# A change to a kernel

A Trainium2 kernel in raw Bass. Each change is traced through the code before it is run; then its result is given, and at the end why.

## The inputs

From the reference program:

~~~python
D_MODEL = 2048
BATCH = 1
SEQ = 256
DEPTH = 2
GRID_W = 64
CTX_LEN = 256
HEAD_DIM = 128
A_Q_HEADS = 8
A_KV_HEADS = 2
B_Q_HEADS = 8
B_KV_HEADS = 2
WINDOW = 128
ATTN_BLOCK = 128
ROPE_THETA = 10000.0
AXIS_DIM = HEAD_DIM // 2
Q_WIDTH = (A_Q_HEADS + B_Q_HEADS) * HEAD_DIM
KV_WIDTH = (A_KV_HEADS + B_KV_HEADS) * HEAD_DIM
ATTN_IN_WIDTH = Q_WIDTH + 2 * KV_WIDTH
HYENA_ORDER = 2
HYENA_IN_WIDTH = (HYENA_ORDER + 1) * D_MODEL
SHORT_CONV = 3
FILTER_EMB = 33
FILTER_HIDDEN = 64
DECAY_TARGET = 1e-2
FAST_DECAY_PCT = 0.3
SLOW_DECAY_PCT = 1.5
MAX_DECAY = math.log(DECAY_TARGET) / FAST_DECAY_PCT
MIN_DECAY = math.log(DECAY_TARGET) / SLOW_DECAY_PCT
D_FF = 4 * D_MODEL
N_MOD = 6
N_ATTN_LAYERS = (DEPTH + 1) // 2
N_HYENA_LAYERS = DEPTH // 2
EPS = 1e-6
kernel_name = 'hybrid_swa_axial_hyena_dit_block'
_drawn_inputs = setup_inputs
def setup_inputs(seed: int = 0) -> dict:
    key = jax.random.key(seed)
    ks = iter(jax.random.split(key, 40))
    def nrm(shape, scale):
        return scale * jax.random.normal(next(ks), shape, jnp.float32)
    D = D_MODEL
    NA = N_ATTN_LAYERS
    NH = N_HYENA_LAYERS
    return {
        'x': nrm((BATCH, SEQ, D), 1.0),
        'c': nrm((BATCH, D), 1.0),
        'ctx': nrm((BATCH, CTX_LEN, D), 1.0),
        'c_ctx': nrm((D,), 1.0),
        'mod_w': nrm((DEPTH, D, N_MOD * D), 0.5 * D ** -0.5),
        'mod_b': nrm((DEPTH, N_MOD * D), 0.01),
        'norm_mix_g': 1.0 + nrm((DEPTH, D), 0.02),
        'norm_mlp_g': 1.0 + nrm((DEPTH, D), 0.02),
        'attn_w_in': nrm((NA, D, ATTN_IN_WIDTH), D ** -0.5),
        'attn_w_out': nrm((NA, Q_WIDTH, D), Q_WIDTH ** -0.5),
        'attn_sink': nrm((NA, A_Q_HEADS), 1.0),
        'attn_q_norm': 1.0 + nrm((NA, HEAD_DIM), 0.02),
        'attn_k_norm': 1.0 + nrm((NA, HEAD_DIM), 0.02),
        'hy_w_in': nrm((NH, D, HYENA_IN_WIDTH), D ** -0.5),
        'hy_b_in': nrm((NH, HYENA_IN_WIDTH), 0.01),
        'hy_conv_w': nrm((NH, SHORT_CONV, HYENA_IN_WIDTH), SHORT_CONV ** -0.5),
        'hy_conv_b': nrm((NH, HYENA_IN_WIDTH), 0.01),
        'hy_f_w1': nrm((NH, FILTER_EMB, FILTER_HIDDEN), FILTER_EMB ** -0.5),
        'hy_f_b1': nrm((NH, FILTER_HIDDEN), 0.1),
        'hy_f_freq1': 1.0 + nrm((NH, FILTER_HIDDEN), 0.02),
        'hy_f_w2': nrm((NH, FILTER_HIDDEN, FILTER_HIDDEN), FILTER_HIDDEN ** -0.5),
        'hy_f_b2': nrm((NH, FILTER_HIDDEN), 0.1),
        'hy_f_freq2': 1.0 + nrm((NH, FILTER_HIDDEN), 0.02),
        'hy_f_w3': nrm((NH, FILTER_HIDDEN, HYENA_ORDER * D), FILTER_HIDDEN ** -0.5),
        'hy_skip': nrm((NH, HYENA_ORDER, D), 0.5),
        'hy_w_out': nrm((NH, D, D), D ** -0.5),
        'hy_b_out': nrm((NH, D), 0.01),
        'mlp_w1': nrm((DEPTH, D, D_FF), D ** -0.5),
        'mlp_w2': nrm((DEPTH, D_FF, D), D_FF ** -0.5),
        'final_g': 1.0 + nrm((D,), 0.02),
    }
def setup_inputs(seed=0):
    import zlib
    import numpy as np
    out = dict(_drawn_inputs(seed))
    spreads = {}
    factors = {'norm_mix_g': 2.884,
     'norm_mlp_g': 4.523,
     'attn_sink': 64.0,
     'attn_q_norm': 8.0,
     'attn_k_norm': 8.0,
     'hy_b_in': 12.164,
     'hy_conv_b': 12.977,
     'hy_f_freq1': 4.704,
     'hy_f_freq2': 5.087,
     'hy_b_out': 200.0,
     'final_g': 24.79}
    for name, (base, spread) in spreads.items():
        noise = np.random.default_rng([zlib.crc32(name.encode()), seed]).standard_normal(out[name].shape)
        drawn = base * np.exp(spread * noise) if base else spread * noise
        out[name] = jnp.asarray(drawn.astype(out[name].dtype))
    for name, factor in factors.items():
        out[name] = (out[name] * factor).astype(out[name].dtype)
    return out
~~~

## The kernel

This version passes the check below. Parts that the changes do not touch are left out, as marked.

~~~python
import math
from contextlib import ExitStack
import numpy as np
import concourse.bass as bass
from concourse import mybir
P = 128
D = 2048
TOK = 256
KB = D // P
D_FF = 4 * D
GRID_W = 64
HEAD = 128
THETA = 10000.0
WINDOW = 128
EPS = 1e-6
# ... lines 16 to 27 left out
UNIT_KB = 4
UNIT_COLS = 256
SLAB = 1024
RING = 4
# ... lines 32 to 38 left out
AX = mybir.AxisListType
ds = bass.ds
# ... lines 41 to 48 left out
IDENT, SWAP, N_CONST = 0, P, 2 * P
# ... lines 50 to 53 left out
    ident = np.eye(P, dtype=f32)
# ... lines 55 to 86 left out
def build(nc, a):
    stack = ExitStack()
    def sem(name):
        return stack.enter_context(nc.semaphore(name))
    def sb(name, shape, dt=F32, scope=None):
        return (scope or stack).enter_context(nc.sbuf_tensor(name, shape, dt))
    with stack:
# ... lines 94 to 100 left out
        gain = sb("gain", [P, 2 * KB])
        gate_bias = sb("gate_bias", [P, KB])
        ones = sb("ones", [P, P])
        mod_part = sb("mod_part", [P, 2, SLAB // P])
        neg_sink = sb("neg_sink", [P, HEADS])
# ... lines 106 to 111 stand in the diff
        raw = sb("raw", [P, RING, UNIT_KB, UNIT_COLS])
        w_hi = sb("w_hi", [P, RING, UNIT_KB, UNIT_COLS], F32R)
# ... lines 114 to 121 left out
        with ExitStack() as early:
# ... lines 123 to 134 left out
            sum_sq = sb("sum_sq", [P, 4, 2 * TOK], scope=s)
            fwd0 = sb("fwd0", [P, 2, 2 * NFREQ], scope=s)
        lat = sb("lat", [P, KB, 2 * TOK], F32R)
        alt = sb("alt", [P, KB, 2 * TOK], F32R)
# ... lines 139 to 148 stand in the diff
            q = sb("q", [P, 8, TOK], scope=s)
            rope = sb("rope", [P, N_ROPE], scope=s)
# ... lines 151 to 161 left out
        ps = stack.enter_context(nc.psum_tensor("ps", [P, 8, 512], F32))
        ps_all = ps[:].rearrange("p b n -> p (b n)")
        spec_dram = nc.dram_tensor("spec_dram", (8, P, 4, 512), F32, kind="Internal").ap()
        ident = const[:, IDENT:IDENT + P]
# ... lines 166 to 168 left out
        def vec(name, i=0, n=1):
            return vecs[:, ds(VECS[name] + i, n)]
# ... lines 171 to 180 left out
        lo_copied, psum_free = sem("lo_copied"), sem("psum_free")
# ... lines 182 to 184 left out
        rows_copied, start_turned, start_summed = sem("rows_copied"), sem("start_turned"), sem("start_summed")
        sq_summed, stat_summed = sem("sq_summed"), sem("stat_summed")
        mod_cols, mod_ready, mod_summed = sem("mod_cols"), sem("mod_ready"), sem("mod_summed")
        started = sem("started")
        silu_exp, silu_v = sem("silu_exp"), sem("silu_v")
# ... lines 190 to 195 stand in the diff
        hid_mm, hid_v, hid_sin = sem("hid_mm"), sem("hid_v"), sem("hid_sin")
        taps_mm, taps_ready = sem("taps_mm"), sem("taps_ready")
        spec_mm, spec_copied, spec_stored = sem("spec_mm"), sem("spec_copied"), sem("spec_stored")
# ... lines 199 to 212 left out
        stored = [sem(f"stored{c}") for c in range(4)]
        T_Q0, T_K, T_V, T_Q, T_OUT, T_MLP0 = 1, 2, 3, 4, 7, 11
        T_HY = T_MLP0 + 32
        T_HOUT = T_HY + 12
        T_MLP1 = T_HOUT + 4
        M_KV, M_ATT = 0, 8
        M_OUT = M_ATT + 8
        M_MLP0 = M_OUT + 8
        M_HY = M_MLP0 + 36
        M_HOUT = M_HY + 16
        M_END = M_HOUT + 4
        FIN_KV, FIN_ATT, FIN_OUT, FIN_MLP0 = 1, 2, 3, 4
        FIN_HY = FIN_MLP0 + 8
        FIN_HOUT = FIN_HY + 4
# ... lines 227 to 266 left out
        def pe_unit(e, T, n, g, j, tile, ready=None, ctx_tile=None):
# ... lines 268 to 288 left out
        def pe_iter(e, T, tile, ready, ctx_tile=None, stats=None, before=None):
# ... lines 290 to 316 left out
        def pe_call(e, T, n, tile, ready, k=None):
# ... lines 318 to 320 left out
        def pe_finish(e, sl_count, fin, n_acc):
            e.wait_ge(slabs_used, 4 * sl_count + 4)
            e.wait_ge(mod_ready, fin + 1)
            for h in range(n_acc):
                for b in range(half):
# ... lines 326 to 339 stand in the diff
            e.activation(w_hi[:, n % RING], raw[:, n % RING], ACT.Copy).then_inc(hi_ready, 1)
        def dve_split(e, T, n):
            e.wait_ge(hi_ready, 8 * T + n + 1)
            e.tensor_tensor(w_lo[:, n % RING], raw[:, n % RING], w_hi[:, n % RING].bitcast(F32),
                            ALU.subtract).then_inc(split_ready, 1)
# ... lines 345 to 354 left out
        def dve_finish(e, fin, dests):
            e.wait_ge(mod_cols, fin + 1)
            for h in range(len(dests)):
                ins = e.tensor_reduce(mod_part[:, h], ps[:, 4 + 2 * h:6 + 2 * h, :].rearrange("p a (b k) -> p (a b) k", k=P),
                                      AX.X, ALU.add)
            ins.then_inc(mod_summed, 1)
            e.wait_ge(mod_summed, fin + 1)
            for h, at in enumerate(dests):
                ins = e.tensor_tensor(mod[:, ds(at, half)], mod_part[:, h], vec("mod_b", at, half), ALU.add)
            ins.then_inc(mod_ready, 1)
            e.wait_ge(mod_ready, fin + 2)
        def dve_close(e, fin, dests, bank):
            e.wait_ge(mod_cols, fin + 1)
            for h, at in enumerate(dests):
                ins = e.tensor_tensor(mod[:, ds(at, half)], ps[:, bank, h * half:(h + 1) * half], vec("mod_b", at, half),
                                      ALU.add)
            ins.then_inc(mod_ready, 1)
            e.sem_inc(mod_summed, 1)
            e.wait_ge(mod_ready, fin + 2)
# ... lines 374 to 379 left out
            def act_head(self, e, T, g):
                self.act_wait(e, T, g)
                e.activation(lo_sum[:, g], self.bank(g, 1), ACT.Copy).then_inc(lo_copied, 1)
# ... lines 383 to 389 left out
            def act_head(self, e, T, g):
                self.act_wait(e, T, g)
                e.activation(lo_sum[:, g], self.bank(g, 1), ACT.Copy, scale=QSCALE).then_inc(lo_copied, 1)
            def dve_head(self, e, T, g):
                e.wait_ge(lo_copied, 2 * T + g + 1)
                if self.i >= 2:
                    e.wait_ge(scores, 8 * (self.i - 1))
                h = 4 * (self.i % 2) + 2 * g
                e.scalar_tensor_tensor(q[:, h:h + 2, :], self.bank(g, 0), QSCALE, lo_sum[:, g],
                                       ALU.mult, ALU.add).then_inc(psum_free, 1)
# ... lines 400 to 402 left out
            def act_head(self, e, T, g):
                self.act_wait(e, T, g)
                e.activation(lo_sum[:, g], self.bank(g, 1), ACT.Copy)
                e.activation(sum_sb[:, g], self.ctx_bank(g, 1), ACT.Copy).then_inc(lo_copied, 1)
            def dve_head(self, e, T, g):
                e.wait_ge(lo_copied, 2 * T + g + 1)
                d = kt[:, 2 * g:2 * g + 2, :]
                e.tensor_tensor(d[:, :, 0:TOK], self.bank(g, 0), lo_sum[:, g], ALU.add)
                e.tensor_tensor(d[:, :, TOK:2 * TOK], self.ctx_bank(g, 0), sum_sb[:, g],
                                ALU.add).then_inc(psum_free, 1)
        class Values(Readout):
            def act_head(self, e, T, g):
                if g == 1:
                    e.wait_ge(units_done, 8 * T + 8)
                    for tb in (0, 2):
                        e.activation(v[:, tb], ps[:, V_BANKS[tb], :], ACT.Copy).then_inc(lo_copied, 1)
            def dve_head(self, e, T, g):
                if g == 1:
                    for tb in (1, 3):
                        e.wait_ge(lo_copied, 2 * T + tb // 2 + 1)
                        e.tensor_scalar(v[:, tb], ps[:, V_BANKS[tb], :], 1.0, None, ALU.mult).then_inc(psum_free, 1)
# ... lines 424 to 427 left out
            def act_head(self, e, T, g):
                self.act_wait(e, T, g)
                e.wait_ge(mod_ready, self.ready)
                for fb in range(2):
                    f = 4 * self.i + 2 * g + fb
                    bias = gate_bias[:, ds(f, 1)] if self.bias else 0.0
                    ins = e.activation(lo_sum[:, g, fb], ps[:, 2 * g + fb, TOK:2 * TOK], ACT.Identity,
                                       bias=bias, scale=mod[:, ds(self.gate + f, 1)])
                ins.then_inc(lo_copied, 1)
# ... lines 437 to 454 left out
            def dve_head(self, e, T, g):
                e.wait_ge(lo_copied, 2 * T + g + 1)
                e.tensor_tensor(sum_sb[:, g], self.bank(g, 0), lo_sum[:, g], ALU.add).then_inc(psum_free, 1)
                e.wait_ge(psum_free, 2 * T + g + 1)
                e.scalar_tensor_tensor(sum_sb[:, g], sum_sb[:, g], 0.0, sum_sb[:, g],
                                       ALU.max, ALU.mult).then_inc(squared, 1)
# ... lines 461 to 468 left out
        class ShortConv(Readout):
            def __init__(self, part, col, n):
                self.part, self.col, self.n = part, col, n
            def act_head(self, e, T, g):
                self.act_wait(e, T, g)
                for fb in range(2):
                    ins = e.activation(lo_sum[:, g, fb], ps[:, 2 * g + fb, TOK:2 * TOK], ACT.Identity,
                                       bias=vec("b_in", self.col + 2 * g + fb))
                ins.then_inc(lo_copied, 1)
            def dve_head(self, e, T, g):
                e.wait_ge(lo_copied, 2 * T + g + 1)
                e.tensor_tensor(sum_sb[:, g], self.bank(g, 0), lo_sum[:, g], ALU.add).then_inc(psum_free, 1)
# ... lines 481 to 487 left out
            def dve_tail(self, e, T, g):
                e.wait_ge(centred, self.n + g + 1)
                for side in range(2):
                    for fb in range(2):
# ... lines 492 to 494 left out
                        ins = e.scalar_tensor_tensor(to, fr, vec("conv_w", 6 * KB * side + self.col + 2 * g + fb), to,
# ... lines 496 to 508 stand in the diff
                    after_unit(n)
                if n == 0 and prev:
# ... lines 511 to 515 left out
                if n == 7:
                    cur.act_head(e, T, 0)
        def act_flush(e, T, r):
# ... lines 519 to 535 stand in the diff
                    prev.dve_tail(e, T - 1, 0)
# ... lines 537 to 546 left out
                if n == 7:
                    cur.dve_head(e, T, 0)
        def dve_flush(e, T, r):
# ... lines 550 to 583 stand in the diff
            A, R, Y, Tm = (t[:, 0:n] for t in temps)
            e.tensor_scalar(A, sums, scale, eps, ALU.mult, ALU.add).then_inc(rs_v, 1)
            e.wait_ge(rs_v, 6 * r + 1)
            e.reciprocal(R, A).then_inc(rs_v, 1)
            e.wait_ge(rs_root, r + 1)
            e.tensor_tensor(Tm, Y, Y, ALU.mult).then_inc(rs_v, 1)
            e.wait_ge(rs_v, 6 * r + 3)
            e.tensor_tensor(Tm, Tm, A, ALU.mult).then_inc(rs_v, 1)
            e.wait_ge(rs_v, 6 * r + 4)
            e.tensor_scalar(Tm, Tm, -0.5, 1.5, ALU.mult, ALU.add).then_inc(rs_v, 1)
            e.wait_ge(rs_v, 6 * r + 5)
            e.tensor_tensor(out, Y, Tm, ALU.mult).then_inc(rs_v, 1)
            e.wait_ge(rs_v, 6 * r + 6)
        def act_root(e, r, n, temps=(rs_a, rs_r, rs_y, rs_t)):
            e.wait_ge(rs_v, 6 * r + 2)
# ... lines 599 to 631 stand in the diff
        def mods(layer, s_):
            return mod[:, (layer * N_MOD + s_) * KB:(layer * N_MOD + s_ + 1) * KB]
        NORM_X = (0, x, gain[:, 0:KB], mods(0, 0), lat)
        NORM_CTX = (1, xc, gain[:, KB:2 * KB], mod_ctx[:, 0:KB], alt)
        NORM_MLP = ((2, x, gain[:, 0:KB], mods(0, 3), lat), (4, x, gain[:, 0:KB], mods(1, 3), lat))
        NORM_HY = (3, x, gain[:, 0:KB], mods(1, 0), lat)
# ... lines 638 to 656 left out
        SL_KV = Slabs(0, [4, 5], 16, M_KV)
# ... lines 658 to 666 left out
        def mod_col(layer, half_):
            return layer * N_MOD * KB + half_ * HB
        G1, G2, G3, G4 = (2 * KB, 5 * KB, 8 * KB, 11 * KB)
        OUT_0, OUT_M0, OUT_H, OUT_M1 = 0, 8, 40, 48
        w_ff = D_FF // D
        block = stack.enter_context(nc.Block())
        @block.sync
        def _(e):
# ... lines 675 to 748 left out
            def mlp(layer, T, q_, sl_up, sl_down):
                sp_call(e, T, 4, a[f"mlp_w1_{layer}"], 0, q_ * D, sl_up)
                sp_call(e, T + 4, 4, a[f"mlp_w2_{layer}"], q_ * D, 0, sl_down)
# ... lines 752 to 765 left out
            sp_call(e, T_HOUT, 4, a["hy_w_out"], 0, 0, SL_HOUT)
            mlp(1, T_MLP1, 0, None, None)
# ... lines 768 to 775 stand in the diff
        def _(e):
            e.sem_inc(units_done, 8)
            e.sem_inc(taps_mm, 4)
            e.sem_inc(mod_cols, 1)
# ... lines 780 to 797 left out
            with e.Fori(0, 2) as cc:
                for par in range(2):
# ... lines 800 to 828 left out
                    e.wait_ge(rows_copied, c + 1)
# ... lines 830 to 834 left out
                    for b in range(half):
                        mm = e.transpose(ps[:, 0, 2 * b:2 * b + 2], rows[:, b * P:(b + 1) * P], ident[0:2, 0:2])
# ... lines 837 to 845 stand in the diff
            def under_values(n):
                if n == 1:
                    e.wait_ge(psum_free, 2 * (T_K + 1))
                if n in (1, 2):
                    pr = n - 1
                    e.wait_ge(b_scaled, 1 + pr)
                    for h in range(2):
                        mm = e.matmul(ps[:, 6 + pr, h * TOK:(h + 1) * TOK], swap,
# ... lines 854 to 931 left out
            woven_unit(31)
# ... lines 933 to 940 stand in the diff
                with e.Fori(0, 4) as i:
                    pe_iter(e, T + i, lat, lambda j: (norm_ready, (9, 17)[layer] + j))
                if layer == 0 and first:
                    pe_finish(e, M_MLP0 + 8, FIN_MLP0, 2)
# ... lines 945 to 953 stand in the diff
            with e.Fori(1, w_ff - 1) as q_:
                mlp_q(0, q_)
            mlp_q(0, w_ff - 1, 3)
            with e.Fori(0, 4) as c:
                def turn(o, hf):
                    if o == 0:
                        e.wait_ge(tapped, 4 * (3 * c + 1))
                        e.wait_ge(mod_ready, FIN_HY + c + 1)
# ... lines 962 to 1003 left out
                e.wait_ge(psum_free, 2 * (T_HY + 3 * c + 2) + 1)
# ... lines 1005 to 1010 left out
                invert(1, 0)
# ... lines 1012 to 1019 stand in the diff
        @block.scalar
        def _(e):
# ... lines 1022 to 1025 left out
            e.activation(silu_e[:], vec("c", 0, 2 * KB), ACT.Exp, scale=-1.0).then_inc(silu_exp, 1)
# ... lines 1027 to 1030 left out
            with e.Fori(0, 4) as c:
                for o in range(2):
# ... lines 1033 to 1042 left out
                    e.dma_start(spec_dram[ds(2 * c + o, 1)].rearrange("a p f c -> (a p) f c"), spec[:]
                                ).then_inc(spec_stored, 16)
                    if o == 0:
                        e.wait_ge(sq_summed, 2 * c + 2)
                        for k, (src, landed) in enumerate(((x, in_x), (xc, in_ctx))):
# ... lines 1048 to 1058 stand in the diff
                    for h in range(2):
                        e.activation(k_sq[:, 2 * h:2 * h + 2, :].rearrange("p a t -> p (a t)"), kt[:, 2 + h, :],
                                     ACT.Square).then_inc(k_squared, 1)
# ... lines 1062 to 1094 left out
            for s_ in range(-4, STEPS):
# ... lines 1096 to 1104 left out
                if s_ in (7, 15, 23):
                    Queries(s_ // 8 + 1).act_head(e, T_Q + s_ // 8, 1)
# ... lines 1107 to 1115 stand in the diff
                    return Gated((G2, G4)[layer], 3, (OUT_M0, OUT_M1)[layer] + 8 * (q_ - 1))
# ... lines 1117 to 1125 stand in the diff
                if n in (2, 3):
                    first.act_head(e, T_OUT, n - 2)
                if n == 5:
                    act_stats(e, 2, 0, T_OUT)
# ... lines 1130 to 1142 stand in the diff
                    e.activation(z_tok[:, hf].rearrange("p a n -> p (a n)"), ps[:, 4 - 2 * o + hf, :],
                                 ACT.Copy).then_inc(tok_ready, 1)
                def under_last(n):
                    if n == 1:
                        copy_turned(0, 0)
# ... lines 1148 to 1156 stand in the diff
                    prev = cur
                act_flush(e, T_HY + 3 * c + 2, prev)
                for hf in range(2):
                    copy_turned(1, hf)
# ... lines 1161 to 1176 stand in the diff
            e.sem_inc(psum_free, 2)
            e.sem_inc(slabs_used, 4)
            for j in range(START_RING):
                e.sem_inc(start_free[j], 1)
            e.sem_inc(mod_ready, 1)
# ... lines 1182 to 1214 left out
            with e.Fori(0, 2) as cc:
                for par in range(2):
# ... lines 1217 to 1244 left out
                    for w in range(2):
                        ins = e.tensor_reduce(mod_part[:, w], ps[:, 4 + 2 * w:6 + 2 * w, :].rearrange(
                            "p a (b k) -> p (a b) k", k=P), AX.X, ALU.add)
                    ins.then_inc(silu_v, 1)
                    e.wait_ge(silu_v, 4 + c)
                    e.tensor_tensor(start_part[:, :, ds(half * c, half)], mod_part[:],
                                    ps[:, 0, 0:2 * half].rearrange("p (b w) -> p w b", w=2), ALU.add).then_inc(start_summed, 1)
            e.wait_ge(start_summed, 5)
            for w, dst in enumerate((mod, mod_ctx)):
# ... lines 1254 to 1266 stand in the diff
            def rotate_keys(dst, bank, n):
                e.tensor_tensor(k_sin, ps[:, bank, :].rearrange("p (a t) -> p a t", a=2), sin_b, ALU.mult)
                e.tensor_tensor(dst, dst, cos_b, ALU.mult).then_inc(k_v, 1)
                e.wait_ge(k_v, n + 1)
                e.tensor_tensor(dst, dst, k_sin, ALU.add).then_inc(k_v, 1)
# ... lines 1272 to 1363 left out
            for n in range(2, 8):
# ... lines 1365 to 1369 left out
                if n == 7:
# ... lines 1371 to 1397 stand in the diff
                    e.wait_ge(z_spec, m + 1)
# ... lines 1399 to 1412 left out
                def skip(o, hf):
                    for fb in range(2 * hf, 2 * hf + 2):
                        ins = e.tensor_scalar(u[:, 0, fb], u[:, 0, fb], vec("skip", o * KB + 4 * c + fb), None, ALU.mult)
                    ins.then_inc(conv_v[hf], 1)
                def under_last(n):
                    if n in (5, 7):
                        multiply(0, (n - 5) // 2)
                        skip(0, (n - 5) // 2)
# ... lines 1421 to 1428 stand in the diff
                    e.wait_ge(conv_v[hf], 6 * c + 3 * o + 1 + 1)
                    e.wait_ge(y_back, 2 * (2 * c + o) + hf + 1)
                    for fb in range(2):
                        z = u[:, 0, 2 * hf + fb]
                        ins = e.scalar_tensor_tensor(z, ps[:, 2 * o + hf, fb * TOK:(fb + 1) * TOK],
                                                     rs_filter[:, ds(o * KB + 4 * c + 2 * hf + fb, 1)], z,
                                                     ALU.mult, ALU.add)
                    ins.then_inc(conv_v[hf], 1)
# ... lines 1437 to 1451 left out
                for hf in range(2):
                    e.wait_ge(z_hi, 2 * c + hf + 1)
# ... lines 1454 to 1477 stand in the diff
    import concourse.bacc as bacc
# ... lines 1479 to 1497 left out
    for layer in range(2):
# ... lines 1499 to 1507 left out
~~~

## The check

Each version is built for the chip and then run in the instruction-level simulator with its race detector on. The run must end, and the outputs must be finite and agree with the reference within bounds. A version can fail by a data race, a semaphore race, a deadlock, NaN or inf, wrong values, a read of memory that it has not written, or a refusal by the build. The simulator fills memory that was never written with NaN and refuses most reads of bytes that still belong to an earlier tile.

## Change 1, to the kernel above

~~~diff
--- before.py
+++ after.py
@@ -106,6 +106,7 @@
         sm = sb("sm", [P, 2, 4])
         rs_a, rs_r = sb("rs_a", [P, 32]), sb("rs_r", [P, 32])
         rs_y, rs_t = sb("rs_y", [P, 32]), sb("rs_t", [P, 32])
+        tok_sum, tok_rs = sb("tok_sum", [P, 4]), sb("tok_rs", [P, 4])
         tap_sums = sb("tap_sums", [P, 2 * KB])
         rs_k, rs_q = sb("rs_k", [P, 8]), sb("rs_q", [P, 2 * HEADS])
         rs_filter = sb("rs_filter", [P, 32])
@@ -139,10 +140,7 @@
         with ExitStack() as s:
             hm = sb("hm", [P, 2, 4, TOK], scope=s)
             sq = sb("sq", [P, 2, 4, TOK], scope=s)
-            rn = [sb(n, [P, 2 * TOK], scope=s) for n in ("rn_a", "rn_r", "rn_y")]
-            rn.append(rn[1])
             xc = sb("xc", [P, KB, TOK], scope=s)
-            rs_tok = sb("rs_tok", [P, 2 * TOK], scope=s)
         with ExitStack() as s:
             probs = [sb(f"probs{j}", [P, 4 * P], scope=s) for j in range(3)]
             probs_t = [sb("probs_t0", [P, 4, P], scope=s)]
@@ -190,6 +188,7 @@
         squares, square_sums = sem("squares"), sem("square_sums")
         rs_v, rs_root = sem("rs_v"), sem("rs_root")
         gains, normed, norm_hi, norm_ready = sem("gains"), sem("normed"), sem("norm_hi"), sem("norm_ready")
+        spread, modulated, scaled = sem("spread"), sem("modulated"), sem("scaled")
         x_hi_added = sem("x_hi_added")
         squared, hidden_hi, hidden_ready = sem("squared"), sem("hidden_hi"), sem("hidden_ready")
         centred, tapped = sem("centred"), sem("tapped")
@@ -326,14 +325,15 @@
                     mm = e.transpose(ps[:, 4 + 2 * h + b // 4, (b % 4) * P:(b % 4 + 1) * P],
                                      acc[:, h, b * P:(b + 1) * P], ident)
             mm.then_inc(mod_cols, 1)
-        def pe_close(e, sl_count, fin, bank):
+        def pe_close(e, sl_count, fin, bank, halves=(0, 1)):
             e.wait_ge(slabs_used, 4 * sl_count + 4)
-            for h in range(2):
+            for h in halves:
                 for b in range(half):
                     at = h * half + b
                     mm = e.matmul(ps[:, bank, at:at + 1], acc[:, h, b * P:(b + 1) * P], ones[:, 0:1],
                                   start=True, stop=True)
-            mm.then_inc(mod_cols, 1)
+            if 1 in halves:
+                mm.then_inc(mod_cols, 1)
         def act_split(e, T, n):
             e.wait_ge(unit_landed[n % RING], 16 * (2 * T + n // 4 - 1))
             e.wait_ge(units_done, 8 * T + n - 3)
@@ -496,13 +496,11 @@
                                                      ALU.mult, ALU.add)
                     ins.then_inc(tapped, 1)
                     e.wait_ge(tapped, 2 * (self.n + g) + side + 1)
-        def act_iter(e, T, prev, cur, norm=None, ctx={}, stats=None, after_unit=None):
-            for n in range(8):
+        def act_iter(e, T, prev, cur, ctx={}, stats=None, after_unit=None, start=0):
+            for n in range(start, 8):
                 act_split(e, T, n)
-                if norm and n < 4:
-                    act_norm_hi(e, norm[0], norm[4], n)
                 if n in ctx:
-                    act_norm_hi(e, 1, alt, ctx[n])
+                    act_norm_hi(e, *NORM_CTX, ctx[n])
                 if stats is not None and n == 5:
                     act_stats(e, *stats, T - 1)
                 if after_unit:
@@ -519,17 +517,13 @@
             r.act_tail(e, T, 0)
             r.act_head(e, T, 1)
             r.act_tail(e, T, 1)
-        def dve_iter(e, T, prev, cur, i, sl, finish=None, norm=None, ctx={}, after_unit=None):
-            for n in range(8):
-                if norm and n < 4:
-                    dve_normalise(e, *norm[:4], n)
+        def dve_iter(e, T, prev, cur, i, sl, finish=None, ctx={}, after_unit=None, start=0):
+            for n in range(start, 8):
                 if n in ctx:
-                    dve_normalise(e, *NORM_CTX[:4], ctx[n])
+                    dve_normalise(e, *NORM_CTX, ctx[n])
                 dve_split(e, T, n)
-                if norm and n < 4:
-                    dve_norm_lo(e, norm[0], norm[4], n)
                 if n in ctx:
-                    dve_norm_lo(e, 1, alt, ctx[n])
+                    dve_norm_lo(e, *NORM_CTX, ctx[n])
                 if after_unit:
                     after_unit(n)
                 if n == 0 and prev:
@@ -550,34 +544,88 @@
             r.dve_tail(e, T, 0)
             r.dve_head(e, T, 1)
             r.dve_tail(e, T, 1)
-        def act_call(e, T, n, prev, kind, norm=None, k=None):
-            act_iter(e, T, prev, kind(0), norm)
+        def act_call(e, T, n, prev, kind, k=None, start=0):
+            act_iter(e, T, prev, kind(0), start=start)
             with e.Fori(1, n) as i:
-                act_iter(e, T + i, kind(i - 1), kind(i), None, {},
-                         None if k is None else (k, i - 1))
+                act_iter(e, T + i, kind(i - 1), kind(i), {}, None if k is None else (k, i - 1))
             return kind(n - 1)
-        def dve_call(e, T, n, prev, kind, sl, finish=None, norm=None):
-            dve_iter(e, T, prev, kind(0), 0, sl, finish, norm)
+        def dve_call(e, T, n, prev, kind, sl, finish=None, start=0):
+            dve_iter(e, T, prev, kind(0), 0, sl, finish, start=start)
             with e.Fori(1, n) as i:
                 dve_iter(e, T + i, kind(i - 1), kind(i), i, sl)
             return kind(n - 1)
+        def squares_before(k):
+            return 8 + 5 * (k - 2)
         def act_stats(e, k, c, T):
             e.wait_ge(psum_free, 2 * T + 2)
-            e.wait_ge(square_sums, 4 * k + c)
+            e.wait_ge(square_sums, squares_before(k) + c)
             e.activation(sq[:, 0], x[:, ds(4 * c, 4), :], ACT.Square).then_inc(squares, 1)
+        def act_stats_half(e, k, h, T):
+            e.wait_ge(psum_free, 2 * T + h + 1)
+            e.activation(sq[:, 1, 2 * h:2 * h + 2], x[:, 12 + 2 * h:14 + 2 * h, :], ACT.Square).then_inc(squares, 1)
         def pe_stats(e, k, c):
-            e.wait_ge(squares, 4 * k + c + 1)
+            e.wait_ge(squares, squares_before(k) + c + 1)
             for kk in range(4):
-                mm = e.matmul(ps_all[:, ds(6 * 512 + TOK * c, TOK)], ones[:], sq[:, 0, kk, :],
-                              start=(kk == 0), stop=(kk == 3))
+                for tb in range(2):
+                    mm = e.matmul(ps_all[:, ds(7 * 512 + 2 * kk + tb + 8 * c, 1)], sq[:, 0, kk, tb * P:(tb + 1) * P],
+                                  ones[:, 0:1], start=True, stop=True)
             mm.then_inc(square_sums, 1)
+        def pe_stats_half(e, k, h):
+            e.wait_ge(squares, squares_before(k) + 4 + h)
+            for kk in range(2):
+                for tb in range(2):
+                    at = 24 + 4 * h + 2 * kk + tb
+                    mm = e.matmul(ps[:, 7, at:at + 1], sq[:, 1, 2 * h + kk, tb * P:(tb + 1) * P], ones[:, 0:1],
+                                  start=True, stop=True)
+            mm.then_inc(square_sums, 1)
+        def pe_spread(e, r, n):
+            e.wait_ge(rs_v, 6 * r + 6)
+            for b in range(n):
+                mm = e.matmul(ps[:, 6, b * P:(b + 1) * P], tok_rs[:, b:b + 1].to_broadcast([P, P]), ident,
+                              start=True, stop=True)
+            mm.then_inc(spread, 1)
         def dve_stats(e, k, r):
-            e.wait_ge(square_sums, 4 * k + 4)
-            sums = rn[0][:, 0:TOK]
-            e.tensor_reduce(sums, ps[:, 6:8, :].rearrange("p a (b t) -> p t (a b)", b=2), AX.X,
+            e.wait_ge(square_sums, squares_before(k) + 5)
+            e.tensor_reduce(tok_sum[:, 0:2], ps[:, 7, 0:32].rearrange("p (k t) -> p t k", t=2), AX.X,
                             ALU.add).then_inc(stat_summed, 1)
-            e.wait_ge(stat_summed, k - 1)
-            dve_rsqrt(e, r, sums, TOK, 1.0 / D, EPS, rs_tok[:, 0:TOK], temps=rn)
+            e.wait_ge(stat_summed, k)
+            dve_rsqrt(e, r, tok_sum[:, 0:2], 2, 1.0 / D, EPS, tok_rs[:, 0:2])
+        def act_enter(e, T, prev, k, r, norm):
+            act_split(e, T, 0)
+            act_stats_half(e, k, 0, T - 1)
+            act_split(e, T, 1)
+            act_split(e, T, 2)
+            prev.act_head(e, T - 1, 1)
+            act_split(e, T, 3)
+            act_stats_half(e, k, 1, T - 1)
+            act_root(e, r, 2)
+            for c in range(4):
+                act_norm_hi(e, *norm, c)
+        def dve_enter(e, T, prev, k, r, norm, before=None, behind=None, finish=None):
+            for n in range(3):
+                dve_split(e, T, n)
+            prev.dve_head(e, T - 1, 1)
+            dve_split(e, T, 3)
+            if before:
+                before()
+            dve_stats(e, k, r)
+            if behind:
+                behind()
+            dve_normalise(e, *norm, 0)
+            for c in range(4):
+                if c < 3:
+                    dve_normalise(e, *norm, c + 1)
+                dve_norm_lo(e, *norm, c)
+            if finish:
+                dve_finish(e, *finish)
+        def pe_enter(e, k, r, *between):
+            pe_stats_half(e, k, 0)
+            if between:
+                between[0]()
+            pe_stats_half(e, k, 1)
+            if len(between) > 1:
+                between[1]()
+            pe_spread(e, r, 2)
         def dve_rsqrt(e, r, sums, n, scale, eps, out, *waits, temps=(rs_a, rs_r, rs_y, rs_t)):
             for w in waits:
                 e.wait_ge(*w)
@@ -599,33 +647,33 @@
             e.activation(temps[2][:, 0:n], temps[1][:, 0:n], ACT.Sqrt).then_inc(rs_root, 1)
         def factors(k):
             at = TOK * (k == 1)
-            return rs_tok[:, at:at + TOK].rearrange("p (a t) -> p a t", a=1).to_broadcast([P, 4, TOK])
+            return ps[:, 6, at:at + TOK].rearrange("p (a t) -> p a t", a=1).to_broadcast([P, 4, TOK])
         def norm_part(k, c):
             return hm[:, 0 if k == 1 else c % 2]
-        def dve_normalise(e, k, src, gains_ap, shift_ap, c):
-            h = norm_part(k, c)
+        def dve_normalise(e, k, src, gains_ap, shift_ap, dst, c):
+            if c == 0:
+                e.wait_ge(spread, max(k, 1))
             if k == 1:
                 e.wait_ge(norm_ready, 4 + c)
-            elif c >= 2 and shift_ap is not None:
+            elif c >= 2:
                 e.wait_ge(norm_ready, 4 * k + c - 1)
-            e.tensor_tensor(h, src[:, ds(4 * c, 4), :], factors(k),
+            e.tensor_tensor(norm_part(k, c), src[:, ds(4 * c, 4), :], factors(k),
                             ALU.mult).then_inc(normed, 1)
-            e.wait_ge(normed, 8 * k + 2 * c + 1)
-            for kk in range(4):
-                kb = ds(4 * c + kk, 1)
-                if shift_ap is None:
-                    ins = e.tensor_scalar(h[:, kk], h[:, kk], gains_ap[:, kb], None, ALU.mult)
-                else:
-                    ins = e.tensor_scalar(h[:, kk], h[:, kk], gains_ap[:, kb], shift_ap[:, kb],
-                                          ALU.mult, ALU.add)
-            ins.then_inc(normed, 1)
-        def dve_norm_lo(e, k, dst, c):
+        def dve_norm_lo(e, k, src, gains_ap, shift_ap, dst, c):
             e.wait_ge(norm_hi, 4 * k + c + 1)
             e.tensor_tensor(dst[:, ds(4 * c, 4), TOK:2 * TOK], norm_part(k, c),
                             dst[:, ds(4 * c, 4), 0:TOK].bitcast(F32), ALU.subtract).then_inc(norm_ready, 1)
-        def act_norm_hi(e, k, dst, c):
-            e.wait_ge(normed, 8 * k + 2 * c + 2)
-            e.activation(dst[:, ds(4 * c, 4), 0:TOK], norm_part(k, c), ACT.Copy).then_inc(norm_hi, 1)
+        def act_norm_hi(e, k, src, gains_ap, shift_ap, dst, c):
+            if c == 0:
+                e.wait_ge(gains, k + 1)
+            e.wait_ge(normed, 4 * k + c + 1)
+            h = norm_part(k, c)
+            for kk in range(4):
+                kb = ds(4 * c + kk, 1)
+                ins = e.activation(h[:, kk], h[:, kk], ACT.Identity, bias=shift_ap[:, kb], scale=gains_ap[:, kb])
+            ins.then_inc(modulated, 1)
+            e.wait_ge(modulated, 4 * k + c + 1)
+            e.activation(dst[:, ds(4 * c, 4), 0:TOK], h, ACT.Copy).then_inc(norm_hi, 1)
         def dve_gain(e, n, dst, scale_cols, g):
             e.scalar_tensor_tensor(dst, scale_cols, 1.0, g, ALU.add, ALU.mult).then_inc(gains, 1)
             e.wait_ge(gains, n)
@@ -768,8 +816,8 @@
             with e.Fori(1, w_ff) as q_:
                 mlp(1, T_MLP1 + 8 * q_, q_, None, None)
             for c in range(4):
-                e.wait_ge(normed, 8 * 5 + 2 * c + 2)
-                e.dma_start(a["y"][:, 4 * c:4 * c + 4, :], hm[:, c % 2]).then_inc(stored[c], 16)
+                e.wait_ge(normed, 4 * 5 + c + 1)
+                e.dma_start(a["y"][:, 4 * c:4 * c + 4, :], (hm, sq)[c // 2][:, c % 2]).then_inc(stored[c], 16)
             for c in range(4):
                 e.wait_ge(stored[c], 16)
         @block.tensor
@@ -837,9 +885,12 @@
                     mm.then_inc(start_turned, 1)
             e.wait_ge(sq_summed, 10)
             for c in range(4):
-                mm = e.matmul(ps[:, 1, :], ones[:], sum_sq[:, c, :], start=(c == 0), stop=(c == 3))
+                for b in range(4):
+                    mm = e.matmul(ps[:, 1, 4 * c + b:4 * c + b + 1], sum_sq[:, c, b * P:(b + 1) * P], ones[:, 0:1],
+                                  start=True, stop=True)
             mm.then_inc(square_sums, 8)
             e.wait_ge(start_summed, 5)
+            pe_spread(e, 0, 4)
             pe_iter(e, T_Q0, lat, lambda j: (norm_ready, 1 + j))
             e.wait_ge(mod_ready, 2)
             pe_iter(e, T_K, lat, lambda j: (norm_ready, 5 + j), alt)
@@ -933,8 +984,7 @@
             with e.Fori(1, 4) as i:
                 pe_iter(e, T_OUT + i, alt, lambda j: (head_ready, 2 + HEADS), None, (2, i - 1))
             e.wait_ge(psum_free, 2 * T_MLP0 - 1)
-            pe_close(e, M_MLP0, FIN_OUT, 4)
-            pe_stats(e, 2, 3)
+            pe_enter(e, 2, 7, lambda: pe_close(e, M_MLP0, FIN_OUT, 4, [0]), lambda: pe_close(e, M_MLP0, FIN_OUT, 4, [1]))
             def mlp_q(layer, q_, k=None, first=False):
                 T = (T_MLP0, T_MLP1)[layer] + 8 * q_
                 h0 = 32 * layer + 8 * q_
@@ -945,9 +995,11 @@
                 elif layer == 0:
                     pe_finish(e, M_MLP0 + 8 * q_ + 8, FIN_MLP0 + 2 * q_, 1)
                 pe_call(e, T + 4, 4, alt, lambda i: lambda j: (hidden_ready, h0 + 2 * j + 2), k)
-                if k is not None:
-                    pe_stats(e, k, 3)
-                if layer == 0:
+                if k == 3:
+                    pe_enter(e, 3, 8, lambda: pe_finish(e, M_MLP0 + 8 * q_ + 12, FIN_MLP0 + 2 * q_ + 1, 1))
+                elif k == 5:
+                    pe_enter(e, 5, 10)
+                elif layer == 0:
                     pe_finish(e, M_MLP0 + 8 * q_ + 12, FIN_MLP0 + 2 * q_ + 1, 1)
             e.wait_ge(mod_ready, FIN_OUT + 2)
             mlp_q(0, 0, None, True)
@@ -1012,8 +1064,7 @@
                 invert(1, 1)
                 pe_finish(e, M_HY + 4 * c + 4, FIN_HY + c, 1)
             pe_call(e, T_HOUT, 4, alt, lambda i: lambda j: (z_ready, 8), 4)
-            pe_stats(e, 4, 3)
-            pe_finish(e, M_END, FIN_HOUT, 1)
+            pe_enter(e, 4, 9, lambda: pe_finish(e, M_END, FIN_HOUT, 1))
             with e.Fori(0, w_ff - 1) as q_:
                 mlp_q(1, q_)
             mlp_q(1, w_ff - 1, 5)
@@ -1048,11 +1099,17 @@
                             e.wait_ge(landed, 16 * (c + 1))
                             e.activation(sq[:, k], src[:, ds(4 * c, 4), :], ACT.Square).then_inc(squares, 1)
                 e.activation(rows[:].rearrange("w (b n) -> w b n", b=2), ps[0:2, 4:6, :], ACT.Copy).then_inc(rows_copied, 1)
-            act_root(e, 0, 2 * TOK, rn)
+            act_root(e, 0, 4)
+            e.wait_ge(spec_stored, 9 * 16)
+            act_split(e, T_Q0, 0)
+            act_split(e, T_Q0, 1)
+            for c in range(4):
+                act_norm_hi(e, *NORM_X, c)
+                if c < 2:
+                    act_split(e, T_Q0, c + 2)
+            act_iter(e, T_Q0, None, Queries(0), {5: 0, 7: 1}, start=4)
             act_root(e, 1, 32)
-            e.wait_ge(spec_stored, 9 * 16)
-            act_iter(e, T_Q0, None, Queries(0), NORM_X, {5: 0, 7: 1})
-            act_iter(e, T_K, Queries(0), Keys(), None, {0: 2, 1: 3})
+            act_iter(e, T_K, Queries(0), Keys(), {0: 2, 1: 3})
             def under_values(n):
                 if n == 4:
                     e.wait_ge(psum_free, 2 * (T_K + 1))
@@ -1107,9 +1164,8 @@
             def mlp(layer, q_, prev, k=None):
                 T = (T_MLP0, T_MLP1)[layer] + 8 * q_
                 h0, n_out = 32 * layer + 8 * q_, (OUT_M0, OUT_M1)[layer] + 8 * q_
-                norm = NORM_MLP[layer] if prev is None else None
-                r = act_call(e, T, 4, prev, lambda i: Hidden(i, h0), norm)
-                return act_call(e, T + 4, 4, r, lambda i: Gated((G2, G4)[layer], i, n_out), None, k)
+                r = act_call(e, T, 4, prev, lambda i: Hidden(i, h0), None, 4 if prev is None else 0)
+                return act_call(e, T + 4, 4, r, lambda i: Gated((G2, G4)[layer], i, n_out), k)
             def mlps(layer, k):
                 mlp(layer, 0, None)
                 def before(q_):
@@ -1117,9 +1173,6 @@
                 with e.Fori(1, w_ff - 1) as q_:
                     mlp(layer, q_, before(q_))
                 mlp(layer, w_ff - 1, before(w_ff - 1), k)
-                T = (T_MLP0, T_MLP1)[layer]
-                act_flush(e, T + 31, before(w_ff))
-                act_stats(e, k, 3, T + 31)
             first = FirstOut(G1, 0, OUT_0)
             for n in range(2, 8):
                 act_split(e, T_OUT + 1, n)
@@ -1130,13 +1183,11 @@
                 if n == 7:
                     Gated(G1, 1, OUT_0).act_head(e, T_OUT + 1, 0)
             with e.Fori(2, 4) as i:
-                act_iter(e, T_OUT + i, Gated(G1, i - 1, OUT_0), Gated(G1, i, OUT_0), None, {}, (2, i - 1))
-            act_flush(e, T_OUT + 3, Gated(G1, 3, OUT_0))
-            act_stats(e, 2, 3, T_OUT + 3)
-            act_root(e, 7, TOK, rn)
+                act_iter(e, T_OUT + i, Gated(G1, i - 1, OUT_0), Gated(G1, i, OUT_0), {}, (2, i - 1))
+            act_enter(e, T_MLP0, Gated(G1, 3, OUT_0), 2, 7, NORM_MLP[0])
             mlps(0, 3)
-            act_root(e, 8, TOK, rn)
-            def hyena(c, norm=None):
+            act_enter(e, T_HY, Gated(G2, 3, OUT_M0 + 24), 3, 8, NORM_HY)
+            def hyena(c, first=False):
                 prev = None
                 def copy_turned(o, hf):
                     e.wait_ge(turned, 2 * (2 * c + o) + hf + 1)
@@ -1148,9 +1199,9 @@
                         copy_turned(0, 1)
                 for k, part in enumerate((2, 0, 1)):
                     cur = ShortConv(k, part * KB + 4 * c, 6 * c + 2 * k)
-                    act_iter(e, T_HY + 3 * c + k, prev, cur, norm if k == 0 else None, {}, None,
-                             under_last if k == 2 else None)
-                    if norm and k == 0:
+                    act_iter(e, T_HY + 3 * c + k, prev, cur, {}, None, under_last if k == 2 else None,
+                             4 if first and k == 0 else 0)
+                    if first and k == 0:
                         e.wait_ge(norm_ready, 16)
                         e.dma_start(fwd[:], a["fwd"]).then_inc(in_fwd, 16)
                         e.dma_start(back[:], a["back"]).then_inc(in_back, 16)
@@ -1161,16 +1212,25 @@
                 for hf in range(2):
                     e.wait_ge(conv_v[hf], 6 * c + 6 + 1)
                     e.activation(alt[:, ds(4 * c + 2 * hf, 2), 0:TOK], u[:, 0, 2 * hf:2 * hf + 2], ACT.Copy).then_inc(z_hi, 1)
-            hyena(0, NORM_HY)
+            hyena(0, True)
             with e.Fori(1, 4) as c:
                 hyena(c)
-            e.wait_ge(gains, 4)
-            r = act_call(e, T_HOUT, 4, None, lambda i: Gated(G3, i, OUT_H, bias=True), None, 4)
-            act_flush(e, T_HOUT + 3, r)
-            act_stats(e, 4, 3, T_HOUT + 3)
-            act_root(e, 9, TOK, rn)
+            r = act_call(e, T_HOUT, 4, None, lambda i: Gated(G3, i, OUT_H, bias=True), 4)
+            act_enter(e, T_MLP1, r, 4, 9, NORM_MLP[1])
             mlps(1, 5)
-            act_root(e, 10, TOK, rn)
+            def scale_last(f, n):
+                for kk in range(n):
+                    xf = x[:, f + kk]
+                    ins = e.activation(xf, xf, ACT.Identity, scale=vec("final_g", f + kk))
+                ins.then_inc(scaled, 1)
+            T = T_MLP1 + 31
+            for c in range(3):
+                scale_last(4 * c, 4)
+            act_stats_half(e, 5, 0, T)
+            Gated(G4, 3, OUT_M1 + 24).act_head(e, T, 1)
+            act_stats_half(e, 5, 1, T)
+            act_root(e, 10, 2)
+            scale_last(12, 4)
         @block.vector
         def _(e):
             e.sem_inc(split_ready, 8)
@@ -1254,13 +1314,23 @@
                 ins = e.tensor_tensor(dst[:, 0:2 * KB], start_part[:, w], vec("mod_b", 0, 2 * KB), ALU.add)
             ins.then_inc(mod_ready, 1)
             e.sem_inc(mod_summed, 1)
-            dve_rsqrt(e, 0, ps[:, 1, :], 2 * TOK, 1.0 / D, EPS, rs_tok[:], (square_sums, 8), temps=rn)
-            dve_rsqrt(e, 1, tap_sums[:], 32, 1.0, EPS, rs_filter[:], (rows_copied, 4))
+            e.wait_ge(square_sums, 8)
+            e.tensor_reduce(tok_sum[:], ps[:, 1, 0:16].rearrange("p (c b) -> p b c", b=4), AX.X,
+                            ALU.add).then_inc(stat_summed, 1)
+            e.wait_ge(stat_summed, 1)
+            dve_rsqrt(e, 0, tok_sum[:], 4, 1.0 / D, EPS, tok_rs[:])
             e.wait_ge(mod_ready, 2)
             dve_gain(e, 1, gain[:, 0:KB], mods(0, 1), vec("mix_g", 0, KB))
             dve_gain(e, 2, gain[:, KB:2 * KB], mod_ctx[:, KB:2 * KB], vec("mix_g", 0, KB))
-            dve_iter(e, T_Q0, None, Queries(0), 0, None, None, NORM_X, {5: 0, 7: 1})
-            dve_iter(e, T_K, Queries(0), Keys(), 0, SL_KV, None, None, {0: 2, 1: 3})
+            dve_normalise(e, *NORM_X, 0)
+            for c in range(4):
+                if c < 3:
+                    dve_normalise(e, *NORM_X, c + 1)
+                dve_split(e, T_Q0, c)
+                dve_norm_lo(e, *NORM_X, c)
+            dve_iter(e, T_Q0, None, Queries(0), 0, None, None, {5: 0, 7: 1}, start=4)
+            dve_rsqrt(e, 1, tap_sums[:], 32, 1.0, EPS, rs_filter[:], (rows_copied, 4))
+            dve_iter(e, T_K, Queries(0), Keys(), 0, SL_KV, None, {0: 2, 1: 3})
             qn, kn = vec("q_norm"), vec("k_norm")
             sin_b = sin.rearrange("p (a t) -> p a t", a=1).to_broadcast([P, 2, TOK])
             cos_b = cos.rearrange("p (a t) -> p a t", a=1).to_broadcast([P, 2, TOK])
@@ -1371,27 +1441,26 @@
                     Gated(G1, 1, OUT_0).dve_head(e, T_OUT + 1, 0)
             with e.Fori(2, 4) as i:
                 dve_iter(e, T_OUT + i, Gated(G1, i - 1, OUT_0), Gated(G1, i, OUT_0), i, SL_OUT)
-            dve_flush(e, T_OUT + 3, Gated(G1, 3, OUT_0))
-            dve_close(e, FIN_OUT, [mod_col(0, 8), mod_col(0, 9)], 4)
-            dve_stats(e, 2, 7)
-            e.wait_ge(mod_ready, FIN_OUT + 2)
-            dve_gain(e, 3, gain[:, 0:KB], mods(0, 4), vec("mlp_g", 0, KB))
+            def gains_mlp0():
+                dve_close(e, FIN_OUT, [mod_col(0, 8), mod_col(0, 9)], 4)
+                dve_gain(e, 3, gain[:, 0:KB], mods(0, 4), vec("mlp_g", 0, KB))
+            dve_enter(e, T_MLP0, Gated(G1, 3, OUT_0), 2, 7, NORM_MLP[0], None, gains_mlp0)
             def mlp(layer, q_, prev, sl_up, sl_down, fin_before, fin_mid):
                 T = (T_MLP0, T_MLP1)[layer] + 8 * q_
                 h0, n_out = 32 * layer + 8 * q_, (OUT_M0, OUT_M1)[layer] + 8 * q_
-                norm = NORM_MLP[layer] if prev is None else None
-                r = dve_call(e, T, 4, prev, lambda i: Hidden(i, h0), sl_up, fin_before, norm)
+                r = dve_call(e, T, 4, prev, lambda i: Hidden(i, h0), sl_up, fin_before, 4 if prev is None else 0)
                 return dve_call(e, T + 4, 4, r, lambda i: Gated((G2, G4)[layer], i, n_out), sl_down, fin_mid)
             mlp(0, 0, None, SL_UP0, sl_mlp0(0, 1), None, (FIN_MLP0, [mod_col(0, 10), mod_col(0, 11)]))
             with e.Fori(1, w_ff) as q_:
                 mlp(0, q_, Gated(G2, 3, OUT_M0 + 8 * (q_ - 1)), sl_mlp0(q_, 0), sl_mlp0(q_, 1),
                     (FIN_MLP0 + 2 * q_ - 1, [mod_col(1, 2 * q_ - 2)]), (FIN_MLP0 + 2 * q_, [mod_col(1, 2 * q_ - 1)]))
-            dve_flush(e, T_MLP0 + 31, Gated(G2, 3, OUT_M0 + 24))
-            dve_stats(e, 3, 8)
-            e.wait_ge(mod_ready, FIN_HY)
-            e.tensor_tensor(gate_bias[:], mods(1, 2), vec("b_out", 0, KB), ALU.mult)
-            dve_gain(e, 4, gain[:, 0:KB], mods(1, 1), vec("mix_g", KB, KB))
-            def hyena(c, before, norm=None):
+            def gains_hyena():
+                e.wait_ge(mod_ready, FIN_HY)
+                e.tensor_tensor(gate_bias[:], mods(1, 2), vec("b_out", 0, KB), ALU.mult)
+                dve_gain(e, 4, gain[:, 0:KB], mods(1, 1), vec("mix_g", KB, KB))
+            dve_enter(e, T_HY, Gated(G2, 3, OUT_M0 + 24), 3, 8, NORM_HY, gains_hyena, None,
+                      (FIN_MLP0 + 7, [mod_col(1, 6)]))
+            def hyena(c, before):
                 prev = None
                 def multiply(o, hf):
                     m = 2 * (2 * c + o) + hf
@@ -1421,8 +1490,8 @@
                 for k, part in enumerate((2, 0, 1)):
                     cur = ShortConv(k, part * KB + 4 * c, 6 * c + 2 * k)
                     dve_iter(e, T_HY + 3 * c + k, prev, cur, k, sl_hy(c),
-                             before if k == 0 else None, norm if k == 0 else None,
-                             {}, under_last if k == 2 else None)
+                             before if k == 0 else None, {}, under_last if k == 2 else None,
+                             4 if before is None and k == 0 else 0)
                     prev = cur
                 dve_flush(e, T_HY + 3 * c + 2, prev)
                 def combine(o, hf):
@@ -1454,24 +1523,25 @@
                     e.tensor_tensor(alt[:, ds(4 * c + 2 * hf, 2), TOK:2 * TOK], u[:, 0, 2 * hf:2 * hf + 2],
                                     alt[:, ds(4 * c + 2 * hf, 2), 0:TOK].bitcast(F32),
                                     ALU.subtract).then_inc(z_ready, 1)
-            hyena(0, (FIN_MLP0 + 7, [mod_col(1, 6)]), NORM_HY)
+            hyena(0, None)
             with e.Fori(1, 4) as c:
                 hyena(c, (FIN_HY + c - 1, [mod_col(1, 6 + c)]))
             dve_finish(e, FIN_HY + 3, [mod_col(1, 10)])
             r = dve_call(e, T_HOUT, 4, None, lambda i: Gated(G3, i, OUT_H), SL_HOUT)
-            dve_flush(e, T_HOUT + 3, r)
-            dve_stats(e, 4, 9)
-            e.wait_ge(mod_ready, FIN_HOUT + 1)
-            dve_gain(e, 5, gain[:, 0:KB], mods(1, 4), vec("mlp_g", KB, KB))
-            mlp(1, 0, None, None, None, (FIN_HOUT, [mod_col(1, 11)]), None)
+            def gains_mlp1():
+                e.wait_ge(mod_ready, FIN_HOUT + 1)
+                dve_gain(e, 5, gain[:, 0:KB], mods(1, 4), vec("mlp_g", KB, KB))
+            dve_enter(e, T_MLP1, r, 4, 9, NORM_MLP[1], gains_mlp1, None, (FIN_HOUT, [mod_col(1, 11)]))
+            mlp(1, 0, None, None, None, None, None)
             with e.Fori(1, w_ff) as q_:
                 mlp(1, q_, Gated(G4, 3, OUT_M1 + 8 * (q_ - 1)), None, None, None, None)
-            dve_flush(e, T_MLP1 + 31, Gated(G4, 3, OUT_M1 + 24))
+            Gated(G4, 3, OUT_M1 + 24).dve_head(e, T_MLP1 + 31, 1)
             dve_stats(e, 5, 10)
+            e.wait_ge(spread, 5)
             for c in range(4):
-                if c >= 2:
-                    e.wait_ge(stored[c - 2], 16)
-                dve_normalise(e, 5, x, vec("final_g", 0, KB), None, c)
+                e.wait_ge(scaled, c + 1)
+                e.tensor_tensor((hm, sq)[c // 2][:, c % 2], x[:, 4 * c:4 * c + 4, :], factors(5),
+                                ALU.mult).then_inc(normed, 1)
 def columns(v):
     return v.reshape(-1, P).T
 def kernel(**inputs):
~~~

### Trace

1. The hunks, in order.
- New SBUF `tok_sum`, `tok_rs` [P,4]; `rn`, `rs_tok` removed.
- New semaphores `spread`, `modulated`, `scaled`.
- `pe_close` split by `halves`, bank 4.
- `act_iter`, `dve_iter`, the call helpers: `norm` removed, `start` added.
- Stats: N=1 matmuls into bank 7 columns 0..31; `act_stats_half` uses `sq[:, 1]`; `pe_spread` writes bank 6; new `*_enter` helpers.
- `factors` reads `ps[:, 6]`; gain and shift move to ACT; `normed` counts 4 per norm.
- Stores come from `hm` and `sq`.
- Start: bank 1 columns 0..15, `pe_spread(e, 0, 4)`; rsqrt 1 moves after T_Q0.
- Call sites use the enter helpers; the tail adds `scale_last`, in place on `x`.

2. Do the stats counts meet? `square_sums` is 8 after the start. `squares_before` gives 8, 13, 18, 23 for k = 2..5. Each k has three `pe_stats` and two halves: 5 increments. `dve_stats` waits for 13 at k=2 and 28 at k=5. `stat_summed` gets 1 at the start, so k=2 brings it to 2, as `wait_ge(stat_summed, k)` asks. Columns `2*kk + tb + 8*c` cover 0..23, the halves `24 + 4*h + 2*kk + tb` cover 24..31, and parity is `tb`, which matches `"p (k t) -> p t k"`. Each matmul has start and stop, and by the Trainium skill, "PSUM — Partial Sum Buffer", a first matmul clears bits, not data, so neighbouring columns survive.

3. `spread` and bank 6. Increments: start 1, then k=2→2, 3→3, 4→4, 5→5; waits `max(k, 1)` and `wait_ge(spread, 5)` agree. `pe_spread` waits `6*r+6`, the last rsqrt step. The rewrite of `tok_rs` at r=7 follows the DVE wait on spread 1. Bank 6 is overwritten by `pe_finish` with `n_acc` 2 (banks 6, 7): `pe_finish(e, M_MLP0 + 8, FIN_MLP0, 2)` comes after four iterations whose first waited `norm_ready` 9..12. `under_values` writes bank 6 after T_K waited `norm_ready` 5..8. Both close. The broadcast stationary operand has step 0 in the free dimension, fp32 from SBUF; on its legality the Trainium skill does not say.

4. `normed` and `modulated`. k=0 gives 1..4, ctx 5..8, k=2 9..12, k=4 17..20, tail 21..24; the store waits `4*5 + c + 1` = 21..24. `modulated` follows the same numbering. `dve_normalise(c+1)` with c+1=2, k=2 waits `norm_ready` 9, made by `dve_norm_lo(0)` issued one trip earlier. `gains` wait k+1: values 1..5 against `dve_gain` n = 1..5, in order.

5. Deadlock at the start? PE waits `rs_v` 6, which needs `act_root(e, 0, 4)`, issued before the `spec_stored` wait. DVE runs rsqrt 1 after T_Q0 and waits `rs_root` 2; ACT issues `act_root(e, 1, 32)` after its own T_Q0 iteration. No cycle in the printed lines. In the enter at T=T_MLP0: `act_stats_half` h=0 waits `psum_free` 2(T-1)+1, from `dve_head(T-1, 0)` at n==7. h=1 waits 2T, from `prev.dve_head(e, T - 1, 1)`. `act_split(T, 3)` waits `units_done` 8T, all units of T-1. At k=3 PE runs `pe_finish` between the halves; it waits `mod_ready` FIN_MLP0+8 = 12 = FIN_HY, the value `gains_hyena` also waits for. It closes without a cycle.

6. `gate_bias`: the ACT wait `gains` 4 was removed, but `act_norm_hi` at k=3, c=0 waits `gains` 4 earlier. `x_hi_added` and the `Gated` DVE head are left out.

7. The tail on ACT. The last `act_iter` is T = T_MLP1+31 (i=3), with `act_stats(5, 2, T-1)` at n==5: `e.activation(sq[:, 0], x[:, ds(8, 4), :], ACT.Square).then_inc(squares, 1)`, value 23+3 = 26. It reads `x[:, 8:12]`. Then `scale_last(8, 4)` writes `x[:, 8..11]` in place. Is that write ordered after the read's completion?
 - Between them: `act_split` n=6, 7 wait `units_done` 8T+3, 8T+4 and `unit_landed`; `act_head(T, 0)` does `act_wait` (left out, by its use PE units of group 0) and `mod_ready`. `scale_last` has no wait at all.
 - The square waits on `psum_free` 2T and comes after split n=5. `units_done` 8T+4 covers units 0..3, which depend on `hi_ready` of splits 0..3, issued before the square.
 - `pe_stats(5, 2)` waits `squares` 26, but its place inside `pe_iter` is left out. Since ACT issues the square only after split 5 and unit 5 needs that split, the place is probably late; no printed ACT wait follows it before `scale_last`.
 - For c=0 and 1: `act_stats` c=2 waits `square_sums` 25, which implies squares 24 and 25 completed. Blocks 0..7 close.
 - For c=2 only same-queue order remains, a write after a read with eleven-odd activations between. The Trainium skill, "PSUM — Partial Sum Buffer", calls the ScalarE queue strict FIFO, which is issue order. This stays an unclosed suspicion.

8. `scale_last(12, 4)`: reads and writes `x[:, 12:16]`, after `act_root(10)` waited `rs_v` 62, which follows `square_sums` 28 and both half squares. That closes. Reads of `x[:, 0:12]` by `scale_last` follow the DVE updates through the `psum_free` 2T wait in `act_stats`.

9. `scaled` counts 1..4 against waits c+1. Tail writes `hm[:,0]`, `hm[:,1]`, `sq[:,0]`, `sq[:,1]`; PE reads of `sq` end at `square_sums` 28, waited in `dve_stats`. The product x·g·rs equals the earlier one. `sq[:, 1]` rewrites at each k follow the earlier `act_root`.

10. Bank 7 against other engines. At k=3, PE writes banks 4-5 only. At k=2 `dve_close` reads bank 4 after `mod_cols`. `pe_stats` for k=3 in the last down call writes bank 7 long after `dve_finish` of FIN_MLP0 read banks 6-7. For k=4, bank use by hyena is partly left out; T_HOUT waits `z_ready` 8.

11. Removed waits. `act_flush`/`dve_flush` tails are gone; whether `Gated` has tails is left out. `e.wait_ge(mod_ready, FIN_OUT + 2)` is kept inside `dve_close` as `fin + 2`. `shift_ap` reads on ACT follow `gains`, which follow those `mod_ready` waits. The memory of `hm`, `sq` overlaps other scopes; removal of `rn` moves `xc` down 6 KiB, and `hm` writes now come from ACT too. The DMA into `fwd` waits `norm_ready` 16. The `dve_iter` behind `dve_enter` begins at n = 4 by `start=4`; lines for `sl` in `dve_iter` are left out. PE `pe_finish` at k=4 overwrites banks 4-5 after `mod_ready` FIN_HOUT+1.

12. Weighing. Counts, values and waits close in steps 2-6 and 8-10. The riskiest new access is `scale_last(8, 4)` writing `x[:, 8:12]` after the same engine's square read it: no printed wait on `squares` 26 or `square_sums` 26 stands between them, and it is met on every schedule if group 0's unit wait does not cover `pe_stats`. The broadcast weight is a possible refusal, without a rule behind it. The forecast is a data race on `x`.

Verdict before the run: it fails with a data race (chance of passing: 45 in 100).

### Result

The version failed with a data race.

~~~text
RaceCondition: Single-core race (core 0)
WRITE(x) without proper synchronization with prior op READ(x) which is Activation instruction #1503, but this WRITE is only synchronized with Activation instructions through #1500.
Prior Instruction I-12359 : ACT Activation out=[dt.float32@sq_set:[[2048, 128], [1, 1024]]] in=[dt.float32@x_set:R[Activation_tmp_12357][[4096, 128], [1, 1024]], 0, 1, 0] func=ActivationFunctionType.Square  update:S[squares]++1
Current Instruction I-12399 : ACT Activation out=[dt.float32@x_set+2048:[[4096, 128], [1, 256]]] in=[dt.float32@x_set+2048:[[4096, 128], [1, 256]], 0, dt.float32@vecs_set+296:[[610, 128], [1, 1]], 0] func=ActivationFunctionType.Identity 
~~~

## Trying a fix

Step 7 found this fault. Prior READ #1503 (I-12359) is the `Square` into `sq` with `squares` 26; WRITE I-12399, at `x_set+2048`, is block 8, the first activation of `scale_last(8, 4)`. Coverage ends at #1500. A wait on `squares` 26 must precede that write.

~~~diff
--- before.py
+++ after.py
@@ -1225,4 +1225,5 @@
                 ins.then_inc(scaled, 1)
             T = T_MLP1 + 31
+            e.wait_ge(squares, squares_before(5) + 3)
             for c in range(3):
                 scale_last(4 * c, 4)
~~~

`squares_before(5) + 3` is 26, reached when the last `act_stats` completes, so every in-place write follows that read. The two half squares that bring 27 and 28 are issued by ACT after the wait, so the count is exact and no cycle arises. Blocks 12 to 15 are already covered by `act_root(e, 10, 2)`. The remaining risk is a second fault in the tail, in `hm`, `sq` or the left-out heads, that the race hid. Chance of passing: 84 in 100.

The patched version passed the check.

The run confirms that the wait for 26 closes the race and that the check finds no other fault in the tail; it was not made on a chip. The patch cures the fault, and it makes blocks 0 to 7 wait for the Square too, which they did not need. The cause's "must precede" holds for completion, not for `squares` alone: `square_sums` 26 implies it. Before `scale_last(8, 4)` alone the wait would serve as well.

## Why change 1 failed

The rule behind the message: a write after a read on ScalarE needs a semaphore wait that covers the read or an explicit drain between them, and queue order does not count. The earlier kernel had no such write, since `dve_normalise` applied `final_g` in `hm`. Chip harm is unsettled: the Trainium skill, "PSUM — Partial Sum Buffer", calls ScalarE's queue strict FIFO, which gives the order of issue and does not decide this case.

The trace in hindsight. Step 7 decided it: it found the unwaited write and why blocks 0..7 close. The result settles that suspicion: the left-out `act_wait` does not cover the Square.

Step 10 is false as worded: "At k=3, PE writes banks 4-5 only". That holds for `pe_finish`; `pe_stats_half` writes bank 7 and `pe_spread` bank 6.

The broadcast stationary operand of steps 3 and 12 stands in the patched version, so the build accepts it. Steps 6, 7, 8, 10 and 11 rested partly on left-out lines, and step 7 guessed the place of `pe_stats`.

To carry over. When a change adds a write, in place or not, to a buffer that the same engine read earlier, find for each block a wait whose value covers that read's completion, or an explicit drain between the two. Check the last loop trip first, where no later trip's wait supplies the cover.
